# A change to a kernel

A Trainium2 kernel in Tile for eight cores. Each change is traced through the code before it is run; then its result is given, and at the end why.

## The inputs

From the reference program:

~~~python
D_MODEL = 1024
BATCH = 1
SEQ = 512
DEPTH = 2
CHUNK = 64
Q_BLOCK = 128
MEM_LEN = 256
BRANCH_D = D_MODEL // 2
N_BRANCH = 3
CONV_D = BRANCH_D
CONV_K = 31
DIFF_HEADS = 4
DIFF_DH = D_MODEL // 16
DIFF_VD = 2 * DIFF_DH
DIFF_D = DIFF_HEADS * DIFF_VD
GMLP_D = BRANCH_D
GMLP_GROUPS = 4
GMLP_GD = GMLP_D // GMLP_GROUPS
GMLP_CHUNK = 128
N_REL_BUCKETS = 32
REL_MAX_DIST = 128
XATTN_HEADS = 4
XATTN_DH = D_MODEL // 8
XATTN_D = XATTN_HEADS * XATTN_DH
D_FF = 2816
FFN_K = 3
EPS = 1e-6
NEG_INF = -1e30
COL_A = 2 * CONV_D
COL_QK = DIFF_HEADS * 2 * DIFF_DH
COL_V = DIFF_D
COL_C = 2 * GMLP_D
COL_G = N_BRANCH * D_MODEL
IN_COLS = COL_A + 2 * COL_QK + COL_V + COL_C + COL_G
SPLITS = (COL_A, COL_A + COL_QK, COL_A + 2 * COL_QK, COL_A + 2 * COL_QK + COL_V, COL_A + 2 * COL_QK + COL_V + COL_C)
kernel_name = 'hybrid_chunk_causal_encoder'
~~~

The reference program's inputs, by name, type and shape, before any split over the cores:

~~~text
x: bfloat16 [1, 512, 1024]
mem: bfloat16 [1, 256, 1024]
rel_bias: bfloat16 [32, 4]
norm_mix_g: bfloat16 [2, 1024]
w_in: bfloat16 [2, 1024, 6656]
gate_b: bfloat16 [2, 3, 1024]
conv_w: bfloat16 [2, 31, 512]
conv_b: bfloat16 [2, 512]
conv_ln_g: bfloat16 [2, 512]
conv_ln_b: bfloat16 [2, 512]
lam_q1: bfloat16 [2, 64]
lam_k1: bfloat16 [2, 64]
lam_q2: bfloat16 [2, 64]
lam_k2: bfloat16 [2, 64]
subln_g: bfloat16 [2, 128]
gmlp_ln_g: bfloat16 [2, 512]
gmlp_ln_b: bfloat16 [2, 512]
w_s: bfloat16 [2, 4, 128, 128]
b_s: bfloat16 [2, 4, 128]
w_br: bfloat16 [2, 3, 512, 1024]
w_out: bfloat16 [2, 1024, 1024]
norm_xattn_g: bfloat16 [2, 1024]
norm_mem_g: bfloat16 [2, 1024]
w_xq: bfloat16 [2, 1024, 512]
w_xkv: bfloat16 [2, 1024, 1024]
w_xo: bfloat16 [2, 512, 1024]
norm_ffn_g: bfloat16 [2, 1024]
w_up: bfloat16 [2, 1024, 5632]
ffn_conv_w: bfloat16 [2, 3, 5632]
ffn_conv_b: bfloat16 [2, 5632]
w_down: bfloat16 [2, 2816, 1024]
norm_final_g: bfloat16 [1024]
~~~

## The kernel

This version passes the check below. Parts that the changes do not touch are left out, as marked.

~~~python
import math
from contextlib import ExitStack
import numpy as np
import ml_dtypes
from concourse import mybir
import concourse.bass as bass
BF = mybir.dt.bfloat16
F32 = mybir.dt.float32
FH = mybir.dt.float16
AF = mybir.ActivationFunctionType
ALU = mybir.AluOpType
AX = mybir.AxisListType
G = [list(range(8))]
DEPTH = 2
EPS = 1e-6
DEBUG = None
def input_shard_spec():
    A = ("core_a", "core_b", "hbm")
    return {
        "x": (None, A, None),
        "w_xkv": (None, None, A),
        "w_down": (None, A, None),
        "rel_bias": (None, ("core_a", "core_b")),
        "conv_w": (None, None, A),
        "conv_b": (None, A),
    }
def _bucket(rel):
    n = np.abs(rel)
    lr = np.log(np.maximum(n, 1).astype(np.float32) / np.float32(8)).astype(np.float32) / np.float32(math.log(16))
    large = np.minimum(8 + (lr * np.float32(8)).astype(np.int32), 15)
    return np.where(rel > 0, 16, 0) + np.where(n < 8, n, large)
def kernel(tc, ins, outs):
    nc = tc.nc
    bf = ml_dtypes.bfloat16
    pid = nc.partition_id()
    oh = np.zeros((128, 640), np.float32)
    rel = np.arange(-511, 128)
# ... lines 38 to 41 left out
    cA_d = nc.inline_tensor(np.concatenate([eye, eye[::-1], id2, cmb], 1).astype(bf), name="c_a")
    oh_d = nc.inline_tensor(oh[0:32].astype(bf), name="c_b")
    cm = np.zeros((8, 128, 66), np.float32)
    for r in range(8):
        cm[r, :, 0:64] = (np.arange(128)[:, None] <= 64 * (r % 2) + np.arange(64)[None, :])
        cm[r, :, 64 + r // 4] = 1.0
    cm_d = nc.inline_tensor(cm.astype(bf), name="c_dyn")
    wvec_d = nc.dram_tensor("wvec_scratch", [1, 640], BF)
    dbg_n = [0]
    def dbg(name, ap):
        if DEBUG is None:
            return
        shape = list(ap.shape)
        t = nc.dram_tensor("dbg_" + name, shape, ap.dtype)
        DEBUG.append("dbg_" + name)
        nc.sync.dma_start(out=t[tuple(slice(None) for _ in shape)], in_=ap)
    with (
        tc.manual_schedule(engines={mybir.EngineType.SP, mybir.EngineType.Pool, mybir.EngineType.PE, mybir.EngineType.DVE, mybir.EngineType.Activation}),
        tc.sbuf_pool(name="const", bufs=1) as cp,
        tc.sbuf_pool(name="wts", bufs=1) as wp,
        tc.sbuf_pool(name="act", bufs=1) as ap_,
        tc.sbuf_pool(name="tmp", bufs=2) as tp,
        tc.psum_pool(name="pmm", bufs=5) as pm,
        tc.psum_pool(name="ptr", bufs=2) as pt,
        tc.psum_pool(name="po", bufs=1) as po,
    ):
        ld = nc.sync
        def mm_tile(shape=(128, 512)):
            return pm.tile(list(shape), F32, name="mm")
        def tr_tile(shape=(128, 512), dt=FH):
            return pt.tile(list(shape), dt, name="tr")
        def bcast_load(eng, tile_ap, src_ap, n):
            eng.dma_start(out=tile_ap, in_=src_ap.unsqueeze(0).to_broadcast([n] + list(src_ap.shape)))
        xb = cp.tile([128, 512], BF, name="xb")
        nc.sync.dma_start(out=xb[0:64, :], in_=ins["x"][0][:, 0:512])
        nc.sync.dma_start(out=xb[64:128, :], in_=ins["x"][0][:, 512:1024])
        mhalf = cp.tile([128, 4], F32, name="mhalf")
        nc.gpsimd.memset(mhalf[:], -0.5)
        warm = cp.tile([128, 1], F32, name="warm")
        nc.scalar.activation(out=warm[:], in_=mhalf[:, 0:1], func=AF.Exp)
        cA = cp.tile([128, 448], BF, name="cA")
        nc.sync.dma_start(out=cA[:], in_=cA_d[:, :])
        ident, flip, id2 = cA[:, 0:128], cA[:, 128:256], cA[:, 256:320]
        def gb_load(src, nm, eng):
            t = cp.tile([128, 2, 512], BF, name=nm)
            for h in range(2):
                bcast_load(eng, t[64 * h:64 * h + 64, :, :], src[:, 512 * h:512 * h + 512], 64)
            return t
        G_mix = gb_load(ins["norm_mix_g"], "G_mix", nc.sync)
        tab = cp.tile([32, 1], BF, name="tab")
        nc.sync.dma_start(out=tab[:], in_=ins["rel_bias"][:, :])
        onehot = ap_.tile([32, 640], BF, name="onehot", tag="gs")
        nc.sync.dma_start(out=onehot[:], in_=oh_d[:, :])
        W = {}
        def kview(ap):
            return ap.rearrange("(k p) f -> p k f", p=128)
        def load_win_a(l):
            w = ins["w_in"][l]
            wqk = wp.tile([128, 8, 128], BF, name="wqk")
            ld.dma_start(out=wqk[:, :, 0:64], in_=kview(w[:, bass.ds(1024 + pid * 64, 64)]))
            ld.dma_start(out=wqk[:, :, 64:128], in_=kview(w[:, bass.ds(1536 + pid * 64, 64)]))
            W["wqk"] = wqk
        def load_wa(l):
            w = ins["w_in"][l]
            wa = wp.tile([128, 8, 128], BF, name="wa")
            ld.dma_start(out=wa[:, :, 0:64], in_=kview(w[:, bass.ds(pid * 64, 64)]))
            ld.dma_start(out=wa[:, :, 64:128], in_=kview(w[:, bass.ds(512 + pid * 64, 64)]))
            W["wa"] = wa
        def load_wv(l):
            w = ins["w_in"][l]
            wv = wp.tile([128, 8, 128], BF, name="wv")
            ld.dma_start(out=wv[:], in_=kview(w[:, bass.ds(2048 + (pid // 2) * 128, 128)]))
            W["wv"] = wv
        def load_wg(l, which=(2, 0, 1)):
            w = ins["w_in"][l]
            if which[0] == 2:
                wg_ = wp.tile([128, 3, 8, 128], BF, name="wg")
                W["wg"] = wg_
            for i in which:
                ld.dma_start(out=W["wg"][:, i, :, :], in_=kview(w[:, bass.ds(3584 + 1024 * i + pid * 128, 128)]))
        def load_wc(l, which=(0, 1, 2, 3)):
            w = ins["w_in"][l]
            if which[0] == 0:
                wc_ = wp.tile([128, 8, 1024], BF, name="wc", tag="wc")
                W["wc"] = wc_
            for q in which:
                ld.dma_start(out=W["wc"][:, 2 * q:2 * q + 2, :], in_=kview(w[256 * q:256 * q + 256, 2560:3584]))
        def load_br(l, which=(2, 0, 1)):
            if which[0] == 2:
                wbr_ = wp.tile([128, 3, 4, 1024], BF, name="wbr", tag="wbr")
                W["br"] = wbr_
            wbr = W["br"]
            for i in which:
                for q in range(2):
                    ld.dma_start(out=wbr[:, i, 2 * q:2 * q + 2, :], in_=kview(ins["w_br"][l, i][256 * q:256 * q + 256, :]))
        def load_out(l):
            wout = wp.tile([128, 8, 1024], BF, name="wout")
            for q in range(4):
                ld.dma_start(out=wout[:, 2 * q:2 * q + 2, :], in_=kview(ins["w_out"][l][256 * q:256 * q + 256, :]))
            W["out"] = wout
        def load_x(l):
            wxx = wp.tile([128, 8192], BF, name="wxx", tag="wc")
            wxq = wxx[:, 0:4096].rearrange("p (k f) -> p k f", k=8)
            wxo = wxx[:, 4096:8192].rearrange("p (k f) -> p k f", k=4)
            for q in range(2):
                ld.dma_start(out=wxq[:, 4 * q:4 * q + 4, :], in_=kview(ins["w_xq"][l][512 * q:512 * q + 512, :]))
            for q in range(2):
                ld.dma_start(out=wxo[:, 2 * q:2 * q + 2, :], in_=kview(ins["w_xo"][l][256 * q:256 * q + 256, :]))
            W["x"] = (wxq, wxo)
        def load_ffn(l):
            wff = wp.tile([128, 8704], BF, name="wff", tag="wbr")
            wup = wff[:, 0:5632].rearrange("p (k f) -> p k f", k=8)
            wdn = wff[:, 5632:8704].rearrange("p (k f) -> p k f", k=3)
            for gq in range(2):
                for q in range(2):
                    ld.dma_start(out=wup[:, 4 * q:4 * q + 4, 352 * gq:352 * gq + 352],
                                 in_=kview(ins["w_up"][l][512 * q:512 * q + 512, bass.ds(2816 * gq + pid * 352, 352)]))
            ld.dma_start(out=wdn[:, 0:2, :], in_=kview(ins["w_down"][l][0:256, :]))
            ld.dma_start(out=wdn[:96, 2, :], in_=ins["w_down"][l][256:352, :])
            W["ffn"] = (wup, wdn)
        scr = cp.tile([1, 8], FH, name="scr")
        def hold(ap):
            nc.sync.dma_start(out=scr[:], in_=ap)
        identh = cp.tile([128, 128], FH, name="identh")
        identf = cp.tile([128, 128], F32, name="identf")
        nc.vector.tensor_copy(out=identf[:], in_=ident)
        nc.vector.tensor_copy(out=identh[:], in_=ident)
        cmbt = cp.tile([128, 128], F32, name="cmbt")
        nc.vector.tensor_copy(out=cmbt[:], in_=cA[:, 320:448])
        id2h = cp.tile([128, 64], F32, name="id2h")
        nc.vector.tensor_scalar(out=id2h[:], in0=id2, scalar1=0.5, scalar2=None, op0=ALU.mult)
        glu = ap_.tile([128, 544], FH, name="glu")
        nc.gpsimd.memset(glu[:], 0.0)
        ones = cp.tile([1, 128], BF, name="ones")
        nc.gpsimd.memset(ones[:], 1.0)
        def rstd_of(src, p, n, scale, eps):
            v = tp.tile([128, 4], F32, name="rv")
            nc.vector.tensor_scalar(out=v[:p, :n], in0=src, scalar1=scale, scalar2=eps, op0=ALU.mult, op1=ALU.add)
            r = tp.tile([128, 4], F32, name="rr")
            nc.gpsimd.tensor_tensor(out=r[:p, :n], in0=v[:p, :n], in1=mhalf[:p, :n], op=ALU.pow)
            return r
        X = ap_.tile([128, 512], F32, name="X")
        nc.vector.tensor_copy(out=X[:], in_=xb[:])
        HV = (slice(0, 256), slice(256, 512))
        def upd_gain(gt, upd=None):
            ss = tp.tile([128, 2], F32, name="ss")
            h = tp.tile([128, 512], F32, name="hx", bufs=1)
            for i, q in enumerate(HV):
                if upd is not None:
                    upd(i, q)
                junk = tp.tile([128, 256], FH, name="junk")
                nc.scalar.activation(out=junk[:], in_=X[:, q], func=AF.Square, accum_out=ss[:, i:i + 1])
                nc.vector.tensor_tensor(out=h[:, q], in0=X[:, q], in1=gt[:, q], op=ALU.mult)
            return h, ss
        def add_from(pss, c):
            def upd(i, q):
                nc.vector.scalar_tensor_tensor(out=X[:, q], in0=pss[i][:, 0:256], scalar=c, in1=X[:, q], op0=ALU.mult, op1=ALU.add)
            return upd
        def fill(n):
            if n > 0:
                ps = po.tile([128, 512], F32, name="fill_ps", tag="o_ps")
                for _ in range(n):
                    nc.tensor.matmul(ps[:], lhsT=ident, rhs=xb[:], start=True, stop=True)
        def sumsq_rows(ss):
            ps = mm_tile()
            for i in range(2):
                nc.tensor.matmul(ps[:, 0:1], lhsT=cmbt[:], rhs=ss[:, i:i + 1], start=(i == 0), stop=(i == 1))
            return ps
        def transp_f(h, mid=None):
            trs = []
            for q in range(2):
                if q == 1 and mid is not None:
                    mid()
                trf = pt.tile([128, 256], F32, name="tr")
                for j in range(2):
                    nc.tensor.transpose(trf[:, 128 * j:128 * j + 128], h[:, 256 * q + 128 * j:256 * q + 128 * j + 128], identf[:])
                trs.append(trf)
            return trs
        def transp_and_rstd(h, ss):
            res = []
            trf = transp_f(h, lambda: res.append(sumsq_rows(ss)))
            return trf, rstd_of(res[0][:, 0:1], 128, 1, 1.0 / 1024, EPS)
        def norm_T(gt, nm, upd=None, mid=None):
            h, ss = upd_gain(gt, upd)
            if upd is not None:
                fill(2)
            trf, r = transp_and_rstd(h, ss)
            if mid is not None:
                mid()
            else:
                fill(2)
            rb = mm_tile()
            nc.tensor.matmul(rb[:, 0:64], lhsT=r[:, 0:1].to_broadcast([128, 128]), rhs=id2h[:], start=True, stop=True)
            if mid is None:
                fill(2)
            rbs = tp.tile([128, 64], F32, name="rbs")
            nc.scalar.copy(out=rbs[:], in_=rb[:, 0:64])
            hs = ap_.tile([128, 512], FH, name=nm)
            for q in range(2):
                nc.vector.tensor_tensor(out=hs[:, 256 * q:256 * q + 256].rearrange("p (m t) -> p m t", m=4),
                                        in0=trf[q][:].rearrange("p (m t) -> p m t", m=4),
                                        in1=rbs[:].unsqueeze(1).to_broadcast([128, 4, 64]), op=ALU.mult)
            return hs
        def kt_of(m):
            return 4 * (m % 2) + m // 2
        def allgather(dst, src, pat="R p f -> S p R f"):
            with tc.collective(replica_groups=G, shared_outs=[dst], sems=1) as cc:
                inc = cc.remote_dma_broadcast_einops(dst, src, remote_sem=cc.sems[0], repeat=pat)
                cc.wait_inc(cc.sems[0], inc, acquire=[dst])
        def ag_T(cg, dst, src):
            sv = src[:].rearrange("p (m f) -> p m f", m=8)
            incs = [cg.remote_dma_broadcast_einops(dst[:, 4 * q:4 * q + 4, :], sv[:, 4 * q:4 * q + 4, :], remote_sem=cg.sems[q],
                                                   repeat="R p m f -> S p m (R f)") for q in range(2)]
            for q in range(2):
                cg.wait_inc(cg.sems[q], incs[q], acquire=[dst[:, 4 * q:4 * q + 4, :]])
        def allgather_T(dst, src):
            with tc.collective(replica_groups=G, shared_outs=[dst[:]], sems=2) as cg:
                ag_T(cg, dst, src)
        def alltoall(dst, src, pat="R p S f -> S p R f"):
            with tc.collective(replica_groups=G, shared_outs=[dst], sems=1) as cc:
                inc = cc.remote_dma_broadcast_einops(dst, src, remote_sem=cc.sems[0], rearrange=pat)
                cc.wait_inc(cc.sems[0], inc, acquire=[dst])
        load_win_a(0)
        load_wa(0)
        dynt = cp.tile([128, 66], BF, name="dynt")
        nc.gpsimd.dma_start(out=dynt[:], in_=cm_d[bass.ds(pid, 1)].rearrange("o p c -> (o p) c"))
        cbt = cp.tile([1, 2, 64], BF, name="cbt")
        nc.gpsimd.dma_start(out=cbt[:], in_=ins["conv_b"][:, :].unsqueeze(0))
        gbr = cp.tile([6, 128], BF, name="gbr")
        nc.gpsimd.dma_start(out=gbr[:], in_=ins["gate_b"][:, :, bass.ds(pid * 128, 128)].rearrange("l a b -> (l a) b"))
        wl = cp.tile([32, 128], BF, name="wl")
        nc.gpsimd.memset(wl[:], 0.0)
        for l in range(DEPTH):
            nc.sync.dma_start(out=wl[16 * l:16 * l + 15, :], in_=ins["conv_w"][l][0:30, :].rearrange("(a b) c -> a (b c)", b=2))
            nc.sync.dma_start(out=wl[16 * l + 15:16 * l + 16, 0:64], in_=ins["conv_w"][l][30:31, :])
        Bt = cp.tile([128, 512], BF, name="Bt")
        wvec = ap_.tile([1, 640], BF, name="wvec", tag="act2")
        wv_pss = []
        def bias_mm():
            wv_ps, wv_ps2 = mm_tile(), mm_tile()
            nc.tensor.matmul(wv_ps[0:1, :], lhsT=tab[:, 0:1], rhs=onehot[:, 0:512], start=True, stop=True)
            nc.tensor.matmul(wv_ps2[0:1, 0:128], lhsT=tab[:, 0:1], rhs=onehot[:, 512:640], start=True, stop=True)
            wv_pss.extend((wv_ps, wv_ps2))
        hT = ap_.tile([128, 8, 512], FH, name="hT1", tag="hT")
        with tc.collective(replica_groups=G, shared_outs=[hT[:]], sems=2) as cg:
            hs = norm_T(G_mix[:, 0, :], "hs1", mid=bias_mm)
            fill(5)
            hold(hs[0:1, 0:8])
            ag_T(cg, hT, hs)
        nc.scalar.copy(out=wvec[:, 0:512], in_=wv_pss[0][0:1, :])
        nc.scalar.copy(out=wvec[:, 512:640], in_=wv_pss[1][0:1, 0:128])
        nc.scalar.dma_start(out=wvec_d[:, :], in_=wvec[:])
        nc.scalar.dma_start(out=Bt[:], in_=bass.AP(wvec_d, 0, [[1, 128], [1, 512]]))
        load_wv(0)
        nc.gpsimd.memset(Bt[64:128, 448:512], -1e30)
        load_wc(0)
        def row_load(nm, p):
            t = cp.tile([p, 2, 512], BF, name=nm + "_t")
            bcast_load(nc.sync, t[:], ins[nm][:, :], p)
            return t
        P_glg, P_glb = row_load("gmlp_ln_g", 128), row_load("gmlp_ln_b", 128)
        load_wg(0, (2,))
        wsl = ap_.tile([64, 8, 128], BF, name="wsl", tag="h2")
        nc.sync.dma_start(out=wsl[:], in_=ins["w_s"][:, :, bass.ds((pid % 2) * 64, 64), :].rearrange("l g t s -> t (l g) s"))
        bsl = cp.tile([1, 8, 64], BF, name="bsl")
        nc.sync.dma_start(out=bsl[:], in_=ins["b_s"][:, :, bass.ds((pid % 2) * 64, 64)].rearrange("l g t -> (l g) t").unsqueeze(0))
        lamt = ap_.tile([64, 4, 2, 64], BF, name="lamt", tag="hs3")
        for i, nm in enumerate(("lam_q1", "lam_q2", "lam_k1", "lam_k2")):
            bcast_load(nc.sync, lamt[:, i, :, :], ins[nm][:, :], 64)
        sgr = cp.tile([2, 128], BF, name="sgr")
        nc.sync.dma_start(out=sgr[:], in_=ins["subln_g"][:, :])
        load_wg(0, (0, 1))
        clr = cp.tile([16, 128], BF, name="clr")
        nc.sync.dma_start(out=clr[0:8, :], in_=ins["conv_ln_g"][:, :].rearrange("l (k p) -> (l k) p", p=128))
        nc.sync.dma_start(out=clr[8:16, :], in_=ins["conv_ln_b"][:, :].rearrange("l (k p) -> (l k) p", p=128))
        M = {}
        def load_mem():
            M["mgr"] = cp.tile([128, 2, 8], BF, name="mgr")
            nc.sync.dma_start(out=M["mgr"][:], in_=ins["norm_mem_g"][:, :].rearrange("l (p k) -> p l k", k=8))
            memr_ = ap_.tile([128, 2, 1024], BF, name="memr", tag="dR")
            M["memr"] = memr_[:]
            m0 = ap_.tile([128, 4096], BF, name="mem0", tag="kvR0")
            m1 = ap_.tile([128, 4096], BF, name="mem1", tag="kvR1")
            wkv1 = cp.tile([128, 8, 128], BF, name="wkv1")
# ... lines 326 to 328 left out
            M["lo"] = [m[:, 3072:4096].rearrange("p (k f) -> p k f", k=8) for m in (m0, m1)]
            nc.sync.dma_start(out=M["memr"], in_=ins["mem"][0].rearrange("(a p) f -> p a f", p=128))
            for l in range(DEPTH):
                nc.sync.dma_start(out=M["wkv"][l], in_=ins["w_xkv"][l].rearrange("(p k) f -> p k f", k=8))
        mg = cp.tile([128, 16], F32, name="mg")
        mr = cp.tile([128, 2], F32, name="mr")
        mss = cp.tile([128, 2], F32, name="mss")
        def mem_sq():
            memr = M["memr"]
            mjunk = tp.tile([128, 1024], BF, name="mjunk", bufs=1, tag="mC")
            for a in range(2):
                nc.scalar.activation(out=mjunk[:], in_=memr[:, a, :], func=AF.Square, accum_out=mss[:, a:a + 1])
        def mem_T():
            memr = M["memr"]
            nc.vector.tensor_copy(out=mg[:], in_=M["mgr"][:].rearrange("p l k -> p (l k)"))
            mrr = rstd_of(mss[:], 128, 2, 1.0 / 1024, EPS)
            for q in range(2):
                tr = pt.tile([128, 1024], BF, name="tr")
                for i in range(4):
                    for a in range(2):
                        nc.tensor.transpose(tr[:, 256 * i + 128 * a:256 * i + 128 * a + 128], memr[:, a, 4 * q + i::8], ident)
                nc.vector.tensor_copy(out=M["T"][:, 4 * q:4 * q + 4, :].rearrange("p k t -> p (k t)"), in_=tr[:])
            nc.vector.tensor_copy(out=mr[:], in_=mrr[:, 0:2])
        kvs = ap_.tile([128, 2, 512], FH, name="kvs")
        selt = cp.tile([128, 2], F32, name="selt")
        def mem_w(l):
            for k in range(8):
                nc.scalar.activation(out=M["hi"][l][:, k, :], in_=M["wkv"][l][:, k, :], func=AF.Copy, scale=mg[:, 8 * l + k:8 * l + k + 1])
                nc.vector.scalar_tensor_tensor(out=M["lo"][l][:, k, :], in0=M["wkv"][l][:, k, :], scalar=mg[:, 8 * l + k:8 * l + k + 1],
                                               in1=M["hi"][l][:, k, :], op0=ALU.mult, op1=ALU.subtract)
        def mem_kv_mm(l):
            pkv = mm_tile()
            for a in range(2):
                for hl, gw in enumerate((M["hi"][l], M["lo"][l])):
                    for k in range(8):
                        nc.tensor.matmul(pkv[:, 128 * a:128 * a + 128], lhsT=M["T"][:, k, 128 * a:128 * a + 128], rhs=gw[:, k, :],
                                         start=(hl + k == 0), stop=(hl + k == 8))
            tok = tp.tile([128, 256], F32, name="tok", tag="zT", bufs=1)
            for a in range(2):
                nc.vector.tensor_scalar(out=tok[:, 128 * a:128 * a + 128], in0=pkv[:, 128 * a:128 * a + 128], scalar1=mr[:, a:a + 1], scalar2=None, op0=ALU.mult)
            return tok
        def mem_kv_fin(l, tok):
            trk = pt.tile([128, 256], F32, name="tr")
            for a in range(2):
                nc.tensor.transpose(trk[:, 128 * a:128 * a + 128], tok[:, 128 * a:128 * a + 128], identf[:])
            nc.vector.tensor_scalar(out=tok[:], in0=tok[:], scalar1=selt[:, 1:2], scalar2=None, op0=ALU.mult)
            tk2 = tp.tile([128, 256], F32, name="tk2", tag="thT", bufs=1)
            nc.vector.scalar_tensor_tensor(out=tk2[:], in0=trk[:], scalar=selt[:, 0:1], in1=tok[:], op0=ALU.mult, op1=ALU.add)
            nc.vector.tensor_copy(out=kvs[:, l, 0:256], in_=tk2[:])
            nc.vector.tensor_tensor(out=kvs[:, l, 256:512], in0=tk2[:], in1=kvs[:, l, 0:256], op=ALU.subtract)
        wcol = cp.tile([128, 32], BF, name="wcol")
        def setup_wcol():
            tr = tr_tile(dt=BF)
            nc.tensor.transpose(tr[:, 0:32], wl[:], ident[0:32, 0:32])
            nc.vector.tensor_scalar(out=wcol[:], in0=tr[:, 0:32], scalar1=0.5, scalar2=None, op0=ALU.mult)
        diag = []
        def make_diag(l):
            d = cp.tile([128, 16, 64], BF, name=f"diag{l}")
            nc.gpsimd.tensor_tensor(out=d[:], in0=id2.unsqueeze(1).to_broadcast([128, 16, 64]),
                                    in1=wcol[:, 16 * l:16 * l + 16].unsqueeze(2).to_broadcast([128, 16, 64]), op=ALU.mult)
            diag.append(d)
        gbias = cp.tile([128, 6], F32, name="gbias")
        def setup_gbias():
            tr = tr_tile(dt=BF)
            nc.tensor.transpose(tr[:, 0:6], gbr[:], ident[0:6, 0:6])
            nc.vector.tensor_scalar(out=gbias[:], in0=tr[:, 0:6], scalar1=0.5, scalar2=None, op0=ALU.mult)
        wsT, fc = [], None
        g_x = [None] * DEPTH
        def setup_ws():
            for l in range(DEPTH):
                tr = tr_tile(dt=BF)
                for g in range(4):
                    nc.tensor.transpose(tr[:, 64 * g:64 * g + 64], wsl[:, 4 * l + g, :], ident[0:64, 0:64])
                t = cp.tile([128, 4, 64], BF, name=f"wsT{l}")
                nc.vector.tensor_tensor(out=t[:], in0=tr[:, 0:256].rearrange("p (g t) -> p g t", g=4),
                                        in1=dynt[:, 0:64].unsqueeze(1).to_broadcast([128, 4, 64]), op=ALU.mult)
                wsT.append(t)
        neglam = cp.tile([64, 2], F32, name="neglam")
        subg = cp.tile([128, 2], F32, name="subg")
        clc = cp.tile([128, 16], F32, name="clc")
        def setup_lam():
            lp = ap_.tile([64, 4, 64], F32, name="lp", tag="xPT")
            nc.vector.tensor_tensor(out=lp[:].rearrange("p (a b) c -> p a b c", a=2), in0=lamt[:, 0:2, :, :], in1=lamt[:, 2:4, :, :], op=ALU.mult)
            ls = cp.tile([64, 4], F32, name="ls")
            nc.vector.tensor_reduce(out=ls[:], in_=lp[:], axis=AX.X, op=ALU.add)
            le = cp.tile([64, 4], F32, name="le")
            nc.scalar.activation(out=le[:], in_=ls[:], func=AF.Exp)
            nc.vector.tensor_tensor(out=neglam[:], in0=le[:, 2:4], in1=le[:, 0:2], op=ALU.subtract)
            for l in range(DEPTH):
                nc.vector.tensor_scalar(out=neglam[:, l:l + 1], in0=neglam[:, l:l + 1], scalar1=-(0.8 - 0.6 * math.exp(-0.3 * l)), scalar2=None, op0=ALU.add)
        def setup_cols():
            tr = tr_tile(dt=BF)
            nc.tensor.transpose(tr[:, 0:2], sgr[:], ident[0:2, 0:2])
            nc.tensor.transpose(tr[:, 2:18], clr[:], ident[0:16, 0:16])
            for l in range(DEPTH):
                li = 0.8 - 0.6 * math.exp(-0.3 * l)
                nc.vector.tensor_scalar(out=subg[:, l:l + 1], in0=tr[:, l:l + 1], scalar1=2.0 * (1.0 - li), scalar2=None, op0=ALU.mult)
            nc.vector.tensor_copy(out=clc[:], in_=tr[:, 2:18])
        def load_fc():
            fcr = ap_.tile([4, 2, 2, 352], BF, name="fcr", tag="dR")
            for gq in range(2):
                nc.sync.dma_start(out=fcr[0:3, :, gq, :], in_=ins["ffn_conv_w"][:, :, bass.ds(2816 * gq + pid * 352, 352)].rearrange("l t c -> t l c"))
                nc.sync.dma_start(out=fcr[3:4, :, gq, :], in_=ins["ffn_conv_b"][:, bass.ds(2816 * gq + pid * 352, 352)].unsqueeze(0))
            return fcr
        def setup_fc(fcr):
            fc = cp.tile([128, 6, 8], F32, name="fc")
# ... lines 435 to 447 left out
        def gelu_stages(ps, out, shape):
            p, n = shape
            sq = tp.tile([128, 512], F32, name="gsq", tag="fy0")
            arg = tp.tile([128, 512], F32, name="garg", tag="fy1")
            th = tp.tile([128, 512], F32, name="gth", tag="fth")
# ... lines 453 to 461 left out
        def gelu2(ps, out, shape):
            for _ in gelu_stages(ps, out, shape):
                pass
        kv_sent = False
        for l in range(DEPTH):
            wqk, wa, wv = W["wqk"], W["wa"], W["wv"]
            wg, wc = W["wg"], W["wc"]
            cR = ap_.tile([64, 8, 64], FH, name="cR")
            oR = ap_.tile([64, 8, 128], F32, name="oR")
            gR = ap_.tile([128, 3, 8, 64], FH, name="gR")
            wcol_stack = ExitStack()
            cc = wcol_stack.enter_context(tc.collective(replica_groups=G, shared_outs=[cR[:], oR[:], gR[:]], sems=5))
            def exch(k, dst, src):
                inc = cc.remote_dma_broadcast_einops(dst, src, remote_sem=cc.sems[k], rearrange="R p S f -> S p R f")
                cc.wait_inc(cc.sems[k], inc, acquire=[dst])
            def u_mm():
                u_ps = mm_tile((128, 512))
                for g in range(4):
                    for m in range(8):
                        nc.tensor.matmul(u_ps[:, 64 * g:64 * g + 64], lhsT=wc[:, kt_of(m), 128 * g:128 * g + 128], rhs=hs[:, 64 * m:64 * m + 64],
                                         start=(m == 0), stop=(m == 7))
                return u_ps
            def u_part():
                u_ps = u_mm()
                u2 = ap_.tile([128, 256], F32, name="u2")
                gelu2(u_ps[:, 0:256], u2[:], (128, 256))
                return u2
            def v_mm():
                v_ps = mm_tile()
                for m in range(8):
                    nc.tensor.matmul(v_ps[:], lhsT=hT[:, m, bass.ds((pid // 2) * 128, 128)], rhs=wc[:, kt_of(m), 512:1024], start=(m == 0), stop=(m == 7))
                return v_ps
            def v_gelu(v_ps):
                v2 = tp.tile([128, 512], F32, name="v2", bufs=1)
                gelu2(v_ps[:], v2[:], (128, 512))
                return v2
            def v_norm(v2):
                st = tp.tile([128, 6], F32, name="bst")
                nc.vector.bn_stats(out=st[:], in_=v2[:])
                mv = tp.tile([128, 2], F32, name="bmv")
                nc.vector.bn_aggr(out=mv[:], in_=st[:])
                r = rstd_of(mv[:, 1:2], 128, 1, 1.0, 4 * EPS)
                vh = tp.tile([128, 512], F32, name="vh", bufs=1)
                nc.vector.scalar_tensor_tensor(out=vh[:], in0=v2[:], scalar=mv[:, 0:1], in1=P_glg[:, l, :], op0=ALU.subtract, op1=ALU.mult)
                vn = tp.tile([128, 512], FH, name="vn", bufs=1)
                nc.vector.scalar_tensor_tensor(out=vn[:], in0=vh[:], scalar=r[:, 0:1], in1=P_glb[:, l, :], op0=ALU.mult, op1=ALU.add)
                return vn
# ... lines 509 to 514 left out
            qT = ap_.tile([64, 512], FH, name="qT")
            kT = ap_.tile([64, 512], FH, name="kT")
# ... lines 517 to 525 left out
            tb = tp.tile([64, 512], F32, name="tb", bufs=1)
            nc.scalar.activation(out=tb[:], in_=ps[64:128, :], func=AF.Tanh, scale=0.5)
            sm = tp.tile([128, 4], F32, name="psum_")
            prs, spss = {}, {}
            def score(i):
                n = 128 * (i + 1)
                s_ps = mm_tile()
                nc.tensor.matmul(s_ps[:, 0:n], lhsT=flip, rhs=Bt[:, 384 - 128 * i:512], start=True, stop=False)
                nc.tensor.matmul(s_ps[:, 0:n], lhsT=qT[:, 128 * i:128 * i + 128], rhs=kT[:, 0:n], start=False, stop=True)
                spss[i] = s_ps
            def soft(i):
                n = 128 * (i + 1)
                s_ps = spss[i]
                nm = tp.tile([128, 1], F32, name="nmax")
                nc.vector.tensor_reduce(out=nm[:], in_=s_ps[:, 0:n], axis=AX.X, op=ALU.max, negate=True)
                pr = tp.tile([128, n], FH, name=f"prob{i}", bufs=1)
                nc.scalar.activation(out=pr[:], in_=s_ps[:, 0:n], func=AF.Exp, bias=nm[:], accum_out=sm[:, i:i + 1])
                prs[i] = pr
            def glu_part():
                nc.vector.scalar_tensor_tensor(out=glu[0:64, 30:542], in0=tb[:], scalar=1.0, in1=ps[0:64, :], op0=ALU.add, op1=ALU.mult)
                nc.vector.tensor_copy(out=glu[64:128, 29:541], in_=glu[0:64, 30:542])
# ... lines 547 to 557 left out
            ri = tp.tile([128, 4], F32, name="rinv")
            nc.vector.reciprocal(out=ri[:], in_=sm[:])
            if l > 0:
                v2 = v_gelu(v_ps)
            psv = mm_tile()
            for t in range(4):
                for m in range(8):
                    nc.tensor.matmul(psv[:, 128 * t:128 * t + 128], lhsT=hT[:, m, 128 * t:128 * t + 128], rhs=wv[:, kt_of(m), :],
                                     start=(m == 0), stop=(m == 7))
            V = ap_.tile([128, 4, 128], FH, name="V")
            nc.scalar.copy(out=V[:].rearrange("p a b -> p (a b)"), in_=psv[:])
            if l == 0:
                v_ps = v_mm()
            PTs = {}
            def ptr(i):
                n = 128 * (i + 1)
                tr = tr_tile()
                for j in range(i + 1):
                    nc.tensor.transpose(tr[:, 128 * j:128 * j + 128], prs[i][:, 128 * j:128 * j + 128], identh[:])
                PTi = ap_.tile([128, i + 1, 128], FH, name=f"PT{i}")
                nc.vector.tensor_copy(out=PTi[:, 0:i + 1, :].rearrange("p a b -> p (a b)"), in_=tr[:, 0:n])
                PTs[i] = PTi
            c_ps = mm_tile()
            def conv(b):
                nc.tensor.matmul(c_ps[:, 64 * b:64 * b + 64], lhsT=ones[:], rhs=cbt[:, l, :], start=True, stop=False)
                for i in range(16):
                    nc.tensor.matmul(c_ps[:, 64 * b:64 * b + 64], lhsT=glu[:, 128 * b + 2 * i:128 * b + 2 * i + 128], rhs=diag[l][:, i, :],
                                     start=False, stop=(i == 15))
# ... lines 586 to 592 left out
            o_ps = po.tile([128, 4, 128], F32, name="o_ps")
# ... lines 594 to 596 left out
            o_s = ap_.tile([64, 4, 2, 128], F32, name="o_s", tag="xPT32")
            for hh in range(2):
                nc.vector.tensor_tensor(out=o_s[:, :, hh, :], in0=o_ps[64 * hh:64 * hh + 64, :, :],
                                        in1=ri[64 * hh:64 * hh + 64, :].unsqueeze(2).to_broadcast([64, 4, 128]), op=ALU.mult)
            exch(1, oR[:], o_s[:].rearrange("p i h v -> p (i h) v"))
            conv(3)
            c_s = ap_.tile([64, 4, 2, 64], FH, name="c_s")
            for hh in range(2):
                nc.scalar.copy(out=c_s[:, :, hh, :], in_=c_ps[64 * hh:64 * hh + 64, 0:256].rearrange("p (b c) -> p b c", b=4))
            exch(0, cR[:], c_s[:].rearrange("p b h c -> p (b h) c"))
            if l == 0:
                load_mem()
                load_br(0, (2, 1))
                v2 = tp.tile([128, 512], F32, name="v2", bufs=1)
                u2 = ap_.tile([128, 256], F32, name="u2")
# ... lines 612 to 621 left out
                next(su_)
            else:
                vn = v_norm(v2)
            gs = ap_.tile([128, 3, 8, 64], FH, name="gs")
            def gate(i):
                ps = mm_tile()
                for m in range(8):
                    nc.tensor.matmul(ps[:], lhsT=wg[:, i, kt_of(m), :], rhs=hT[:, m, :], start=(m == 0), stop=(m == 7))
                nc.scalar.activation(out=gs[:, i, :, :].rearrange("p s t -> p (s t)"), in_=ps[:], func=AF.Tanh, scale=0.5,
                                     bias=gbias[:, 3 * l + i:3 * l + i + 1])
                exch(2 + i, gR[:, i, :, :], gs[:, i, :, :])
            def sv_part():
                sv_ps = mm_tile()
                for g in range(4):
                    nc.tensor.matmul(sv_ps[:, 64 * g:64 * g + 64], lhsT=ones[:], rhs=bsl[:, 4 * l + g, :], start=True, stop=False)
                    nc.tensor.matmul(sv_ps[:, 64 * g:64 * g + 64], lhsT=vn[:, 128 * g:128 * g + 128], rhs=wsT[l][:, g, :], start=False, stop=True)
                ycT = ap_.tile([128, 4, 64], FH, name="ycT")
                nc.vector.tensor_tensor(out=ycT[:].rearrange("p a b -> p (a b)"), in0=sv_ps[:, 0:256], in1=u2[:], op=ALU.mult)
                dbg(f"yc{l}", ycT[:])
                return ycT
            gate(2)
            if l == 0:
                vn = v_norm(v2)
                nc.vector.tensor_copy(out=selt[:], in_=dynt[:, 64:66])
                gate(0)
                setup_ws()
                setup_lam()
                setup_cols()
                mem_sq()
                gate(1)
                hold(gs[0:1, 1, 0, 0:8])
                load_br(0, (0,))
                load_out(0)
                G_x = gb_load(ins["norm_xattn_g"], "G_x", nc.sync)
                load_x(0)
                fcr = load_fc()
                G_f = gb_load(ins["norm_ffn_g"], "G_f", nc.sync)
                g_fin = cp.tile([128, 512], BF, name="g_fin")
                for h in range(2):
                    bcast_load(nc.sync, g_fin[64 * h:64 * h + 64, :], ins["norm_final_g"][512 * h:512 * h + 512], 64)
            od = tp.tile([64, 4, 128], F32, name="od", bufs=1)
            o4 = oR[:].rearrange("p (h m) v -> p h m v", m=2)
            nc.vector.scalar_tensor_tensor(out=od[:], in0=o4[:, :, 1, :], scalar=neglam[:, l:l + 1], in1=o4[:, :, 0, :], op0=ALU.mult, op1=ALU.add)
            oss = tp.tile([64, 4], F32, name="oss")
            ojk = tp.tile([64, 128], FH, name="ojk", bufs=1)
# ... lines 667 to 669 left out
            st = tp.tile([64, 6], F32, name="bst2")
            nc.vector.bn_stats(out=st[:], in_=cRf)
            mv = tp.tile([64, 2], F32, name="bmv2")
            nc.vector.bn_aggr(out=mv[:], in_=st[:])
            rc = rstd_of(mv[:, 1:2], 64, 1, 1.0, EPS)
            ro = rstd_of(oss[:], 64, 4, 1.0 / 128, EPS)
            if l > 0:
                gate(0)
            ycT = sv_part()
            za = tp.tile([64, 512], F32, name="za", bufs=1)
            nc.vector.tensor_scalar(out=za[:], in0=cRf, scalar1=mv[:, 0:1], scalar2=rc[:64, 0:1], op0=ALU.subtract, op1=ALU.mult)
            rdg = tp.tile([64, 4, 64], F32, name="rdg", bufs=1)
            nc.vector.tensor_tensor(out=rdg[:], in0=identf[0:64, 0:64].unsqueeze(1).to_broadcast([64, 4, 64]),
                                    in1=ro[:64, 0:4].unsqueeze(2).to_broadcast([64, 4, 64]), op=ALU.mult)
            if l == 0:
                mem_T()
                mem_w(0)
                tok = mem_kv_mm(0)
                make_diag(1)
                mem_kv_fin(0, tok)
            else:
                gate(1)
            wbr, wout = W["br"], W["out"]
            def br(i, yT):
                b_ps = mm_tile()
                for f in range(8):
                    for k in range(4):
                        nc.tensor.matmul(b_ps[:, 64 * f:64 * f + 64], lhsT=wbr[:, i, k, 128 * f:128 * f + 128], rhs=yT[:, k, :],
                                         start=(k == 0), stop=(k == 3))
                return b_ps
            def gmul(out, i, b_ps, q):
                nc.vector.scalar_tensor_tensor(out=out[:, q], in0=gR[:, i, :, :].rearrange("p r t -> p (r t)")[:, q], scalar=1.0,
                                               in1=b_ps[:, q], op0=ALU.add, op1=ALU.mult)
            ALL = slice(0, 512)
            trz = pt.tile([128, 256], F32, name="tr")
            for k in range(4):
                nc.tensor.transpose(trz[:, 64 * k:64 * k + 64], za[:, 128 * k:128 * k + 128], identf[0:64, 0:64])
            zT = tp.tile([128, 4, 64], F32, name="zT", bufs=1)
            thT = tp.tile([128, 4, 64], F32, name="thT", bufs=1)
            nc.vector.tensor_tensor(out=zT[:], in0=trz[:].rearrange("p (k t) -> p k t", k=4),
                                    in1=clc[:, 4 * l:4 * l + 4].unsqueeze(2).to_broadcast([128, 4, 64]), op=ALU.mult)
            nc.vector.tensor_tensor(out=zT[:], in0=zT[:], in1=clc[:, 8 + 4 * l:12 + 4 * l].unsqueeze(2).to_broadcast([128, 4, 64]), op=ALU.add)
            nc.scalar.activation(out=thT[:], in_=zT[:], func=AF.Tanh, scale=0.5)
            tr = pt.tile([128, 256], F32, name="tr")
            for k in range(4):
                nc.tensor.matmul(tr[:, 64 * k:64 * k + 64], lhsT=od[:, k, :], rhs=rdg[:, k, :], start=True, stop=True)
            bC = br(2, ycT)
            ybT = ap_.tile([128, 4, 64], FH, name="ybT")
            nc.scalar.activation(out=ybT[:].rearrange("p a b -> p (a b)"), in_=tr[:], func=AF.Identity, scale=subg[:, l:l + 1])
            yaT = ap_.tile([128, 4, 64], FH, name="yaT")
# ... lines 720 to 722 left out
            mC = tp.tile([128, 512], F32, name="mC", bufs=1)
            gmul(mC, 2, bC, ALL)
            mA = tp.tile([128, 512], F32, name="mA", bufs=1, tag="vh")
            mB = tp.tile([128, 512], F32, name="mB", bufs=1, tag="v2")
            order = (1, 0) if l == 0 else (0, 1)
            b1 = br(order[0], (yaT, ybT)[order[0]])
            gmul(mA, order[0], b1, ALL)
            nc.vector.tensor_tensor(out=mC[:], in0=mC[:], in1=mA[:], op=ALU.add)
            b2 = br(order[1], (yaT, ybT)[order[1]])
            mT = ap_.tile([128, 8, 64], FH, name="mT")
# ... lines 733 to 736 left out
            fill(3)
            w_pss = [mm_tile(), mm_tile()]
            for f0 in (0, 4):
                for q in range(2):
# ... lines 741 to 746 left out
            kvR = ap_.tile([128, 8, 512], FH, name=f"kvR{l}")
# ... lines 748 to 762 left out
            h2 = ap_.tile([128, 2, 512], FH, name="h2")
            for i, q in enumerate(HV):
                nc.scalar.copy(out=h2[:, 0, q], in_=trf[i][:])
                nc.vector.tensor_tensor(out=h2[:, 1, q], in0=trf[i][:], in1=h2[:, 0, q], op=ALU.subtract)
            rs = tp.tile([128, 1], F32, name="xrs")
            nc.vector.tensor_scalar(out=rs[:], in0=r[:, 0:1], scalar1=128 ** -0.5, scalar2=None, op0=ALU.mult)
            q_ps = mm_tile()
            for g in range(4):
                for hl in range(2):
# ... lines 772 to 775 left out
            xq = ap_.tile([128, 2, 4, 64], FH, name="xq")
# ... lines 777 to 779 left out
            nm = tp.tile([128, 2], F32, name="xnm")
            xp = tp.tile([128, 2, 256], FH, name="xp", bufs=1)
            sm = tp.tile([128, 2], F32, name="xsm")
            ri = tp.tile([128, 2], F32, name="xri")
            xPT = ap_.tile([128, 4, 128], FH, name="xPT")
# ... lines 785 to 811 left out
            xoT = ap_.tile([128, 4, 64], FH, name="xoT")
# ... lines 813 to 832 left out
            hF = ap_.tile([128, 8, 512], FH, name="hT2", tag="hT")
# ... lines 834 to 841 left out
            def conv_taps(ps, y, f, t0, t1, base):
                p = f.shape[0]
                nc.scalar.activation(out=y[:p, t0:t1], in_=ps[:p, t0 - base:t1 - base], func=AF.Identity, scale=f[:, 4 * l + 2:4 * l + 3],
                                     bias=f[:, 4 * l + 3:4 * l + 4])
                for d in (1, 2):
                    lo = max(t0, d)
                    nc.vector.scalar_tensor_tensor(out=y[:p, lo:t1], in0=ps[:p, lo - d - base:t1 - d - base], scalar=f[:, 4 * l + 2 - d:4 * l + 3 - d],
                                                   in1=y[:p, lo:t1], op0=ALU.mult, op1=ALU.add)
            def silu(p, y, th):
                nc.vector.scalar_tensor_tensor(out=y[:p, :], in0=th[:p, :], scalar=1.0, in1=y[:p, :], op0=ALU.add, op1=ALU.mult)
            for j in range(3):
                p = 128 if j < 2 else 96
                a = ap_.tile([128, 512], FH, name=f"act{j}")
                ys = []
                for gq in range(2):
                    c0 = 352 * gq + 128 * j
                    f = fc[:p, 3 * gq + j, :]
                    y = tp.tile([128, 512], F32, name=f"fy{gq}")
# ... lines 860 to 868 left out
                    if gq == 0:
                        th = tp.tile([128, 512], F32, name="fth")
# ... lines 871 to 879 left out
            ds_ = ap_.tile([128, 8, 512], FH, name="ds_", tag="hT")
            dR = ap_.tile([128, 8, 512], FH, name="dR")
# ... lines 882 to 910 left out
            def upd_ffn(i, q):
                ps = mm_tile()
                for R in range(8):
                    nc.tensor.matmul(ps[:, 0:256], lhsT=identh[:], rhs=dR[:, R, q], start=(R == 0), stop=(R == 7))
                nc.vector.scalar_tensor_tensor(out=X[:, q], in0=ps[:, 0:256], scalar=0.5, in1=X[:, q], op0=ALU.mult, op1=ALU.add)
            if l + 1 < DEPTH:
                hs = norm_T(G_mix[:, l + 1, :], "hs1", upd_ffn)
                dbg(f"xffn{l}", X[:])
                hT = ap_.tile([128, 8, 512], FH, name="hT1", tag="hT")
# ... lines 920 to 926 left out
        hfin = tp.tile([128, 512], BF, name="hfin", bufs=1)
        nc.vector.tensor_scalar(out=hfin[:, 0:256], in0=h[:, 0:256], scalar1=r[:, 0:1], scalar2=None, op0=ALU.mult)
        nc.scalar.activation(out=hfin[:, 256:512], in_=h[:, 256:512], func=AF.Copy, scale=r[:, 0:1])
        fin = ap_.tile([128, 8, 512], BF, name="hT2", tag="hT")
# ... lines 931 to 940 left out
~~~

## The check

Each version is built for the chip and then run in the instruction-level simulator with its race detector on. The run must end, and the outputs must be finite and agree with the reference within bounds. A version can fail by a data race, a semaphore race, a deadlock, NaN or inf, wrong values, a read of memory that it has not written, or a refusal by the build. The simulator fills memory that was never written with NaN and refuses most reads of bytes that still belong to an earlier tile. Tile gives a tile its slot at its first write; tiles of one tag take their slots in the order in which the code first writes them, while other ready work may be reordered; a deadlock over slots is found when the kernel is built. The race detector takes semaphore waits and drains, with what follows from them, as order. Queue order serves between TensorE's matmuls and transposes, except in the row-tile case below; on another engine it does not order a compute instruction's write after an earlier compute instruction's read, whatever the distance. It also counts as data races, when nothing orders them, two engines on one PSUM bank and 32-partition quadrant, reads included; two matmuls from different row tiles of one tiling mode into one bank and quadrant; and two Pool instructions in which different Q7 cores both read or both write the same 16 partitions, the cores being counted from each operand's start partition. A wait on an engine's compute instruction covers its earlier compute instructions. Most reads of SBUF or PSUM bytes last written under another tensor's name are refused, padding included.

## Change 1, to the kernel above

~~~diff
--- before.py
+++ after.py
@@ -72,6 +72,10 @@
             return pt.tile(list(shape), dt, name="tr")
         def bcast_load(eng, tile_ap, src_ap, n):
             eng.dma_start(out=tile_ap, in_=src_ap.unsqueeze(0).to_broadcast([n] + list(src_ap.shape)))
+        tab = cp.tile([32, 1], BF, name="tab")
+        nc.scalar.dma_start(out=tab[:], in_=ins["rel_bias"][:, :])
+        onehot = ap_.tile([32, 640], BF, name="onehot", tag="gs")
+        nc.scalar.dma_start(out=onehot[:], in_=oh_d[:, :])
         xb = cp.tile([128, 512], BF, name="xb")
         nc.sync.dma_start(out=xb[0:64, :], in_=ins["x"][0][:, 0:512])
         nc.sync.dma_start(out=xb[64:128, :], in_=ins["x"][0][:, 512:1024])
@@ -87,11 +91,14 @@
             for h in range(2):
                 bcast_load(eng, t[64 * h:64 * h + 64, :, :], src[:, 512 * h:512 * h + 512], 64)
             return t
+        Bt = cp.tile([128, 512], BF, name="Bt")
+        wvec = ap_.tile([1, 640], BF, name="wvec", tag="act2")
+        wv_ps, wv_ps2 = mm_tile(), mm_tile()
+        nc.tensor.matmul(wv_ps[0:1, :], lhsT=tab[:, 0:1], rhs=onehot[:, 0:512], start=True, stop=True)
+        nc.tensor.matmul(wv_ps2[0:1, 0:128], lhsT=tab[:, 0:1], rhs=onehot[:, 512:640], start=True, stop=True)
+        nc.scalar.copy(out=wvec[:, 0:512], in_=wv_ps[0:1, :])
+        nc.scalar.copy(out=wvec[:, 512:640], in_=wv_ps2[0:1, 0:128])
         G_mix = gb_load(ins["norm_mix_g"], "G_mix", nc.sync)
-        tab = cp.tile([32, 1], BF, name="tab")
-        nc.sync.dma_start(out=tab[:], in_=ins["rel_bias"][:, :])
-        onehot = ap_.tile([32, 640], BF, name="onehot", tag="gs")
-        nc.sync.dma_start(out=onehot[:], in_=oh_d[:, :])
         W = {}
         def kview(ap):
             return ap.rearrange("(k p) f -> p k f", p=128)
@@ -262,37 +269,27 @@
                 inc = cc.remote_dma_broadcast_einops(dst, src, remote_sem=cc.sems[0], rearrange=pat)
                 cc.wait_inc(cc.sems[0], inc, acquire=[dst])
         load_win_a(0)
+        nc.sync.dma_start(out=wvec_d[:, :], in_=wvec[:])
         load_wa(0)
-        dynt = cp.tile([128, 66], BF, name="dynt")
-        nc.gpsimd.dma_start(out=dynt[:], in_=cm_d[bass.ds(pid, 1)].rearrange("o p c -> (o p) c"))
-        cbt = cp.tile([1, 2, 64], BF, name="cbt")
-        nc.gpsimd.dma_start(out=cbt[:], in_=ins["conv_b"][:, :].unsqueeze(0))
-        gbr = cp.tile([6, 128], BF, name="gbr")
-        nc.gpsimd.dma_start(out=gbr[:], in_=ins["gate_b"][:, :, bass.ds(pid * 128, 128)].rearrange("l a b -> (l a) b"))
         wl = cp.tile([32, 128], BF, name="wl")
         nc.gpsimd.memset(wl[:], 0.0)
         for l in range(DEPTH):
             nc.sync.dma_start(out=wl[16 * l:16 * l + 15, :], in_=ins["conv_w"][l][0:30, :].rearrange("(a b) c -> a (b c)", b=2))
             nc.sync.dma_start(out=wl[16 * l + 15:16 * l + 16, 0:64], in_=ins["conv_w"][l][30:31, :])
-        Bt = cp.tile([128, 512], BF, name="Bt")
-        wvec = ap_.tile([1, 640], BF, name="wvec", tag="act2")
-        wv_pss = []
-        def bias_mm():
-            wv_ps, wv_ps2 = mm_tile(), mm_tile()
-            nc.tensor.matmul(wv_ps[0:1, :], lhsT=tab[:, 0:1], rhs=onehot[:, 0:512], start=True, stop=True)
-            nc.tensor.matmul(wv_ps2[0:1, 0:128], lhsT=tab[:, 0:1], rhs=onehot[:, 512:640], start=True, stop=True)
-            wv_pss.extend((wv_ps, wv_ps2))
         hT = ap_.tile([128, 8, 512], FH, name="hT1", tag="hT")
         with tc.collective(replica_groups=G, shared_outs=[hT[:]], sems=2) as cg:
-            hs = norm_T(G_mix[:, 0, :], "hs1", mid=bias_mm)
+            hs = norm_T(G_mix[:, 0, :], "hs1", mid=lambda: None)
             fill(5)
+            nc.sync.dma_start(out=Bt[:], in_=bass.AP(wvec_d, 0, [[1, 128], [1, 512]]))
             hold(hs[0:1, 0:8])
             ag_T(cg, hT, hs)
-        nc.scalar.copy(out=wvec[:, 0:512], in_=wv_pss[0][0:1, :])
-        nc.scalar.copy(out=wvec[:, 512:640], in_=wv_pss[1][0:1, 0:128])
-        nc.scalar.dma_start(out=wvec_d[:, :], in_=wvec[:])
-        nc.scalar.dma_start(out=Bt[:], in_=bass.AP(wvec_d, 0, [[1, 128], [1, 512]]))
         load_wv(0)
+        dynt = cp.tile([128, 66], BF, name="dynt")
+        nc.sync.dma_start(out=dynt[:], in_=cm_d[bass.ds(pid, 1)].rearrange("o p c -> (o p) c"))
+        cbt = cp.tile([1, 2, 64], BF, name="cbt")
+        nc.sync.dma_start(out=cbt[:], in_=ins["conv_b"][:, :].unsqueeze(0))
+        gbr = cp.tile([6, 128], BF, name="gbr")
+        nc.sync.dma_start(out=gbr[:], in_=ins["gate_b"][:, :, bass.ds(pid * 128, 128)].rearrange("l a b -> (l a) b"))
         nc.gpsimd.memset(Bt[64:128, 448:512], -1e30)
         load_wc(0)
         def row_load(nm, p):
@@ -643,11 +640,9 @@
             if l == 0:
                 vn = v_norm(v2)
                 nc.vector.tensor_copy(out=selt[:], in_=dynt[:, 64:66])
+                mem_sq()
                 gate(0)
-                setup_ws()
                 setup_lam()
-                setup_cols()
-                mem_sq()
                 gate(1)
                 hold(gs[0:1, 1, 0, 0:8])
                 load_br(0, (0,))
@@ -675,6 +670,10 @@
             ro = rstd_of(oss[:], 64, 4, 1.0 / 128, EPS)
             if l > 0:
                 gate(0)
+            else:
+                setup_ws()
+                setup_cols()
+                mem_T()
             ycT = sv_part()
             za = tp.tile([64, 512], F32, name="za", bufs=1)
             nc.vector.tensor_scalar(out=za[:], in0=cRf, scalar1=mv[:, 0:1], scalar2=rc[:64, 0:1], op0=ALU.subtract, op1=ALU.mult)
@@ -682,7 +681,6 @@
             nc.vector.tensor_tensor(out=rdg[:], in0=identf[0:64, 0:64].unsqueeze(1).to_broadcast([64, 4, 64]),
                                     in1=ro[:64, 0:4].unsqueeze(2).to_broadcast([64, 4, 64]), op=ALU.mult)
             if l == 0:
-                mem_T()
                 mem_w(0)
                 tok = mem_kv_mm(0)
                 make_diag(1)
~~~

### Trace

1. The hunks, in order.
   - Hunk 1: `tab` and `onehot` (tag `gs`) are loaded earlier, from the ACT queue instead of SP.
   - Hunk 2: `Bt`, `wvec` (tag `act2`), two `mm` PSUM tiles, two matmuls and two ACT copies move ahead of `G_mix`.
   - Hunk 3: the write to `wvec_d` moves to SP after `load_win_a(0)`. `bias_mm` becomes an empty lambda. The `Bt` load moves to SP, inside the collective. `dynt`, `cbt` and `gbr` move from the Pool queue to SP, after `load_wv(0)`.
   - Hunk 4: `mem_sq` moves ahead of `gate(0)`; `setup_ws` and `setup_cols` leave that place.
   - Hunk 5: after `rc` and `ro`, layer 0 runs `setup_ws`, `setup_cols`, `mem_T`, all ahead of `sv_part`. This touches `tr` slots and the tp tags `rv` and `rr`.
   - Hunk 6: the old `mem_T()` call after `rdg` is removed.

2. Hunk 1: are the new ACT loads legal and complete before use? Both are plain BF copies, and the Trainium skill says a DMA issued from ACT is HWDGE and cannot cast. `rel_bias` already went into the same BF tile from SP, and `oh_d` is built with `.astype(bf)`, so no cast arises. The `tab` and `onehot` bytes reach the PE through tracked tile reads. ACT issues these two DMAs before `warm`, and neither waits on anything.

3. Hunk 2: `mm_tile` is defined above the new place. `wv_ps[0:1, :]` is 512 fp32, one bank of 2 KiB; `wv_ps2` takes a second `mm` slot of five. Each ACT copy reads only what its matmul wrote: 512 columns, then 128. The reads free both slots. In `norm_T` the next `mm` tiles are `sumsq_rows` and `rb`, slots three and four, so they need no release at all. The queues run tab/onehot DMA, then PE, then ACT; no arrow points back.

4. Hunk 3: is the DRAM round trip ordered? `nc.sync.dma_start(out=wvec_d[:, :], in_=wvec[:])` and later `in_=bass.AP(wvec_d, 0, [[1, 128], [1, 512]])` sit on one SP queue, and queue order does not make the second see the first's data. Both name the tensor `wvec_d`, so the write and the read form a tracked dependence carried by a semaphore, whichever queue issues them. The read spans elements 0 to 127+511 = 638, within 640 written. The SP write waits on ACT copies that wait only on step 3's chain.

5. The `Bt` memset on Pool, rows 64:128 and columns 448:512, follows the load in the code and overlaps it, so it is a tracked write after write. `hold` already puts an SP DMA inside the same collective, and `Bt` is not a shared output.

6. `dynt`, `cbt` and `gbr` on SP: is a `pid` address legal there? `load_win_a` uses `bass.ds(1024 + pid * 64, 64)` on `nc.sync`. The constant `cm_d` is bf16, matching `dynt`. The readers (`conv`, `setup_gbias`, `selt`, `setup_ws`) come later than the SP loads, and SP there waits only for `hs`, which uses none of the three.

7. `mem_sq` ahead of `gate(0)`: it reads `memr`, whose DMA is issued by `load_mem()` earlier; SP reaches that before `hold(gs[0:1, 1, 0, 0:8])`. Its `mjunk` (1024 BF, 2048 bytes, tag `mC`) is written before the real `mC`. ACT waits for a load that does not wait for ACT.

8. `setup_lam` stays before `od`, the first reader of `neglam`. `setup_ws` fills `wsT` immediately before `sv_part` reads it. `setup_cols` writes `subg` and `clc` before `zT` and `ybT`. Each of their `tr` tiles is evacuated by DVE before another two are needed.

9. `mem_T` in its new place calls `rstd_of`, which makes `r = tp.tile([128, 4], F32, name="rr")`. The pool is `tc.sbuf_pool(name="tmp", bufs=2)`, and no `bufs=` overrides it. So tag `rr` has two slots. The sequence of `rr` tiles in layer 0 is now:
   - `v_norm`'s `r`: read by `vn`, done.
   - `rc = rstd_of(mv[:, 1:2], 64, ...)`: call its slot A.
   - `ro = rstd_of(oss[:], 64, 4, ...)`: slot B.
   - `mrr = rstd_of(mss[:], 128, 2, ...)`: needs slot A again.

10. When does slot A come free? The only reader of `rc` is `za`: `scalar1=mv[:, 0:1], scalar2=rc[:64, 0:1]`, which now stands after `mem_T()` and `sv_part()`. The reader of `ro` is `rdg`, later still. Before the change both stood ahead of `mem_T`, so both slots could be freed first. Now both are held when `mrr` is to be written.

11. Does anything tie that to a cycle? The Pool instruction writing `mrr`, `nc.gpsimd.tensor_tensor(out=r[:p, :n], ...)`, must wait for the DVE instruction `za`. Inside `mem_T`, DVE must run `nc.vector.tensor_copy(out=mr[:], in_=mrr[:, 0:2])`, which waits for that Pool write. `mr` precedes `za` on DVE. So `mr` waits for `mrr`, `mrr` for slot A, slot A for `za`, and `za` sits behind `mr`.

12. Could the scheduler lift `za` over `mr`? `tc.manual_schedule(engines={...})` lists SP, Pool, PE, DVE and Activation, so DVE keeps the written order. The other tag in `rstd_of`, `rv`, gives no such trouble: each `v` is read by its own `pow` at once. The lines left out near `cRf` lie before `rc` and cannot read it.

13. Hunk 6 only removes the old call. `mem_w(0)` and `mem_kv_mm(0)` still follow `mem_T` and would find `mg`, `M["T"]` and `mr` written, had the cycle not come first. Lines defining `M["T"]` and `M["wkv"]` are left out, and nothing here rests on them.

14. Weighing: the startup moves all close on tracked dependences. The `rr` cycle holds on every order the manual schedule permits, for layer 0 on all cores, and is met while slots are assigned at the build. If the slot were instead handed over, `za` would read bytes of a later tile, but slot release waits for every accessor, so this is the weaker alternative. The forecast is a deadlock over the two `rr` slots.

Verdict before the run: it deadlocks (chance of passing: 4 in 100).

### Result

The version deadlocked.

~~~text
concourse.bass_interp.DeadlockException: Deadlock detected!
Tile rr_689 (needed by I-690, InstTensorTensor from kernel.py::188) is waiting for a slot of tag 'rr' (without tag= or offset=, a tile's tag is its name) of pool 'tmp' (bufs=2); all of that tag's slots are held by rr_660, rr_664.
Tile wff_961 (needed by I-962, InstDMACopy from kernel.py::164) is waiting for a slot of tag 'wbr' of pool 'wts' (bufs=1); all of that tag's slots are held by wbr_501.
If the tiles on a line above must be live at the same time, raise bufs= for their tag or give some of them another tag.
Core 0, ins I-711, InstTensorCopy from kernel.py::348 deadlocked waiting for instruction I-690, InstTensorTensor from kernel.py::188 to complete in instruction I-711
Core 0, ins I-722, InstTensorTensor from kernel.py::636 deadlocked waiting for instruction I-711, InstTensorCopy from kernel.py::348 to start in instruction I-722
Core 0, ins I-724, InstTensorScalarPtr from kernel.py::679 deadlocked waiting for instruction I-722, InstTensorTensor from kernel.py::636 to start in instruction I-724
Core 0, ins I-726, InstTensorTensor from kernel.py::681 deadlocked waiting for instruction I-724, InstTensorScalarPtr from kernel.py::679 to start in instruction I-726
Core 0, ins I-728, InstTensorScalarPtr from kernel.py::354 deadlocked waiting for instruction I-726, InstTensorTensor from kernel.py::681 to start in instruction I-728
Core 0, ins I-730, InstTensorScalarPtr from kernel.py::354 deadlocked waiting for instruction I-728, InstTensorScalarPtr from kernel.py::354 to start in instruction I-730
Core 0, ins I-732, InstTensorScalarPtr from kernel.py::354 deadlocked waiting for instruction I-730, InstTensorScalarPtr from kernel.py::354 to start in instruction I-732
Core 0, ins I-738, InstTensorScalarPtr from kernels/tile
~~~

## Trying a fix

Steps 9 to 11 found it: rr_689 is `mrr`, rr_660 is `rc`, rr_664 is `ro`; I-711 is the `mr` copy, ahead of I-724, `za`. The wff_961 line follows from this stall. Three `rr` slots suffice and keep `mem_T` ahead of `sv_part`.

~~~diff
--- before.py
+++ after.py
@@ -185,5 +185,5 @@
             v = tp.tile([128, 4], F32, name="rv")
             nc.vector.tensor_scalar(out=v[:p, :n], in0=src, scalar1=scale, scalar2=eps, op0=ALU.mult, op1=ALU.add)
-            r = tp.tile([128, 4], F32, name="rr")
+            r = tp.tile([128, 4], F32, name="rr", bufs=3)
             nc.gpsimd.tensor_tensor(out=r[:p, :n], in0=v[:p, :n], in1=mhalf[:p, :n], op=ALU.pow)
             return r
~~~

With three slots, `mrr` takes the one that `v_norm`'s `r` held, whose reader `vn` precedes it on DVE. `rc` and `ro` keep theirs until `za` and `rdg`. Elsewhere at most two are live. The cost is one small slot of four fp32 per partition, against an SBUF total that is not printed. The left-out definition of `M["T"]` could hide a second slot conflict, since `mem_T` now writes it earlier; that seems unlikely. Chance of passing: 86 in 100.

The patched version passed the check.

The run confirms the count: with three `rr` slots the build no longer stalls, the `wff_961` line went with it, and `rv` needed no change. It was not run on a chip. The patch cures the fault for the check, adds no order and keeps `mem_T` ahead of `sv_part`; it gives up one small SBUF slot. The forecast's risk about `M["T"]` was a guess at left-out lines, and did not come true. Its "Elsewhere at most two are live" also rests on left-out lines; the pass shows only that three slots are enough. Moving `za` and `rdg` ahead of `mem_T()` is another place to mend, untested.

## Why change 1 failed

The deciding rule is that a slot is freed only after every accessor of its tile. The check's text does not spell it out; the message shows it, since both slots are still held while the two readers are stuck. Before the change `za` and `rdg` stood ahead of `mem_T()` on DVE, so either slot could be freed before `mrr` was written.

On a chip. The build stops while the instructions are being ordered, so no program exists and nothing reaches a chip.

The trace in hindsight. The forecast was right, and by the real cause. Step 9's two slots and its last three tiles, with steps 10 to 12, decided it, and these hold.

False details:
- Step 6, "SP there waits only for `hs`": the `Bt` load on SP must also wait for the `wvec_d` store, and so for the ACT copies, as step 4 itself says.
- Step 4, "wait only on step 3's chain": on ACT the copies also stand behind `warm`, which waits for the Pool memset of `mhalf`; this closes no circle.
- Step 7, "a load that does not wait for ACT": on SP the `memr` load stands behind the `wvec_d` store and `hold(hs[0:1, 0:8])`, which wait for earlier ACT instructions; being earlier, these close no circle.
- Step 8, "immediately before `sv_part` reads it": `setup_cols` and `mem_T` stand between.
- Step 9, "The sequence of `rr` tiles in layer 0 is now": four are listed, but `norm_T` at the start makes one earlier, which is read before these, and later calls in layer 0, `norm_T` at its end among them, make more after them; none of these changes the count at `mrr`.

Step 10's "The only reader of `rc`" holds for printed lines; some later lines are left out. The patched version keeps every startup move and the new places of `mem_sq`, `setup_ws`, `setup_cols` and `mem_T`, so the check accepts them.

To carry over. When a call that allocates from a rotating tag is moved between another tile's write and its reader, count the tiles of that tag with uses still to come at that point against `bufs`, helper functions included. If they fill `bufs`, and the uses that would free a slot wait in turn for that call's result, as when they are queued behind it on an engine kept in written order, no slot can ever be freed.
